# A change to a kernel

A Trainium2 kernel in Tile. Each change is traced through the code before it is run; then its result is given, and at the end why.

## The inputs

From the reference program:

~~~python
D_MODEL = 1024
BATCH = 1
SEQ = 128
DEPTH = 2
DEC_BATCH = 1
DEC_SEQ = 256
PAST_LEN = 128
GRID_W = 64
HEAD_DIM = 64
WIDTH_A = D_MODEL // 2
N_HEADS_A = WIDTH_A // HEAD_DIM
WIDTH_B = D_MODEL // 4
N_GROUPS_B = 4
GROUP_B = WIDTH_B // N_GROUPS_B
WIDTH_C = D_MODEL // 4
N_GROUPS_C = 4
GROUP_C = WIDTH_C // N_GROUPS_C
CHUNK = 128
MIX_WIDTH = WIDTH_A + WIDTH_B + WIDTH_C
PROJ_WIDTH = 3 * WIDTH_A + WIDTH_B + 2 * WIDTH_C
WIN_ROWS_MAX = 8
WIN_COLS = 16
D_FF = ((8 * D_MODEL // 3 + 127) // 128) * 128
N_SUB = 3
EPS = 1e-6
NEG = -1e30
kernel_name = 'hybrid_natten_fnet_gmlp_diffusion_step'
_first_inputs = setup_inputs
_narrow_inputs = setup_inputs
~~~

The reference program's inputs, by name, type and shape:

~~~text
x_prompt: float32 [1, 128, 1024]
x_sample: float32 [1, 256, 1024]
cache_k: float32 [1, 2, 128, 8, 64]
cache_v: float32 [1, 2, 128, 8, 64]
c: float32 [1, 1024]
c_ctx: float32 [1024]
ada_w: float32 [2, 1024, 9216]
ada_b: float32 [2, 9216]
norm_pre: float32 [2, 3, 1024]
norm_post: float32 [2, 3, 1024]
ffn_w_in: float32 [2, 2, 1024, 5632]
ffn_w_out: float32 [2, 2, 2816, 1024]
w_in: float32 [2, 1024, 2304]
w_out: float32 [2, 1024, 1024]
rpb: float32 [2, 8, 15, 31]
gmlp_norm: float32 [2, 4, 64]
gmlp_w: float32 [2, 4, 128, 128]
gmlp_b: float32 [2, 4, 128]
~~~

## The kernel

This version passes the check below.

~~~python
import numpy as np
import concourse.bass as bass
from concourse import mybir
F32 = mybir.dt.float32
F32R = mybir.dt.float32r
AF = mybir.ActivationFunctionType
ALU = mybir.AluOpType
AX = mybir.AxisListType
PSUM = bass.MemoryType.PSUM
P = 128
D = 1024
KT = D // P
LAYERS = 2
TP = 128
TS = 256
T = TP + TS
FF = 2816
FT = FF // P
HEADS = 8
HD = 64
EPS = 1e-6
BIG = 1e30
RANGES = ((0, 0, TP), (1, TP, T))
def fragment(ap, dims, offset=0):
    return bass.AP(tensor=ap.tensor, offset=ap.offset + offset, ap=dims)
HOLD = 5
ADA = 3
AHEAD = 3
GROUP = 4
BY_PE = (0, 1, 3, 5, 7)
def model(nc, tc, a, o):
    from contextlib import ExitStack
    ctx = ExitStack()
    pool = lambda name, bufs=1, **kw: ctx.enter_context(tc.tile_pool(name=name, bufs=bufs, **kw))
    cst = pool("cst")
    wp = pool("wp", 2)
    tp = pool("tp", 2)
    act = pool("act")
    pm = pool("pm", 6, space=PSUM)
    px = pool("px", 2, space=PSUM)
    ctx.enter_context(tc.manual_schedule())
    def load(name, shape, where=cst):
        t = where.tile(shape, F32, name="c_" + name)
        nc.sync.dma_start(out=t, in_=a[name])
        return t
    ones = cst.tile([P, P], F32, name="ones")
    nc.vector.memset(ones, 1.0)
    ccol = load("ccol", [P, KT, 2])
    nc.scalar.activation(ccol, ccol, AF.Silu)
    cb = cst.tile([P, 2, D], F32, name="cb")
    for j in range(2):
        nc.sync.dma_start(out=cb[:, j, :], in_=fragment(a["crow"], [[0, P], [1, D]], j * D))
        nc.scalar.activation(cb[:, j, :], cb[:, j, :], AF.Silu)
    adab = load("ada_b", [P, LAYERS, 9, KT])
    npre = load("norm_pre", [P, LAYERS * 3, KT])
    x = cst.tile([P, KT, T], F32, name="x")
    zero = cst.tile([P, P], F32, name="zero")
    nc.vector.memset(zero, 0.0)
    eps = cst.tile([P, 2], F32, name="eps")
    nc.vector.memset(eps[:, 0:1], EPS)
    nc.vector.memset(eps[:, 1:2], EPS * EPS)
    junk = cst.tile([P, D], F32, name="junk")
    warm = cst.tile([P, 1], F32, name="warm")
    mods = {(l, b): cst.tile([P, KT, 2], F32, name=f"mod{l}_{b}") for l in range(LAYERS) for b in range(9)}
    def ada_load(key, where=wp, **kw):
        l, b, f = key
        w = where.tile([P, D], F32, name="adaw", **(kw or dict(tag="ada", bufs=ADA)))
        nc.sync.dma_start(out=w, in_=a["ada_w"][l, b * KT + f])
        return key, w
    def ada_tail(key, w):
        l, b, f = key
        s = tp.tile([P, 1], F32, tag="s1", name="s1")
        nc.scalar.activation(w, w, AF.Copy, accum_out=s)
        nc.gpsimd.tensor_tensor(out=mods[l, b][:, f, 1:2], in0=s, in1=adab[:, l, b, f:f + 1], op=ALU.add)
    def ada_sum(key, w, share, ctxs=(0, 1)):
        l, b, f = key
        m = mods[l, b]
        for j in [0] if share else ctxs:
            nc.vector.tensor_tensor_reduce(
                out=junk, in0=w, in1=cb[:, j, :], scale=1.0, scalar=adab[:, l, b, f:f + 1],
                op0=ALU.mult, op1=ALU.add, accum_out=m[:, f, j:j + 1])
        if share:
            nc.gpsimd.tensor_tensor(out=w, in0=w, in1=cb[:, 1, :], op=ALU.mult)
    order = [(l, b, f) for l in range(LAYERS) for b in range(9) for f in range(KT)]
    order = [t for t in order if t[0] or t[1] > 1]
    coming, summing, owed, done = [], [], [0], set()
    def need(l, b):
        while (l, b) > (0, 1) and not all((l, b, f) in done for f in range(KT)):
            print("late", l, b)
            ada_some(1)
    def ada_more(n):
        for _ in range(n):
            if order:
                coming.append(ada_load(order.pop(0)))
    def ada_some(n):
        for t in summing:
            ada_tail(*t)
            done.add(t[0])
        owed[0] += n
        n = min(owed[0], 2, len(coming))
        owed[0] -= n
        begin, summing[:] = coming[:n], coming[:n]
        for t in begin:
            coming.remove(t)
            ada_sum(*t, True)
        ada_more(ADA - len(coming) - len(summing))
    def split(hi, lo, src, eng=None):
        nc.scalar.copy(hi, src)
        (eng or nc.vector).tensor_tensor(out=lo, in0=src, in1=hi, op=ALU.subtract)
    stream = []
    for l in range(LAYERS):
        for i in range(2):
            for m in range(FT):
                stream += [(a["ffn_w_in"][l, i, m], D), (a["ffn_w_in"][l, i, FT + m], D)]
            for m in range(KT):
                w = a["ffn_w_out"][l, i, m]
                stream += [(w[:, :1024], 1024), (w[:, 1024:2048], 1024), (w[:, 2048:], 768)]
            if i == 0:
                stream += [(a["w_in"][l, m], D) for m in range(18)] + [(a["w_out"][l, m], D) for m in range(KT)]
    raws, parts_of, at = [], [], [0]
    def load_to(n):
        for src, w in stream[len(raws):n]:
            raw = wp.tile([P, 1024], F32, tag="raw", bufs=AHEAD, name="raw")
            nc.sync.dma_start(out=raw[:, :w], in_=src)
            raws.append(raw)
    def split_to(n, eng=None):
        for i in range(len(parts_of), min(n, len(stream))):
            w = stream[i][1]
            hi = wp.tile([P, 1024], F32R, tag="whi", bufs=HOLD, name="whi")
            lo = wp.tile([P, 1024], F32R, tag="wlo", bufs=HOLD, name="wlo")
            split(hi[:, :w], lo[:, :w], raws[i][:, :w], eng)
            parts_of.append((hi, lo))
            load_to(i + 1 + AHEAD)
    def take(n=1):
        at[0] += n
        split_to(at[0] - n + HOLD)
        return parts_of[at[0] - n:at[0]]
    def mm3(ps, whi, wlo, hhi, hlo, start, stop):
        nc.tensor.matmul(ps, whi, hhi, start=start, stop=False)
        nc.tensor.matmul(ps, whi, hlo, start=False, stop=False)
        nc.tensor.matmul(ps, wlo, hhi, start=False, stop=stop)
    def bank(where=None):
        where = where or pm
        return where.tile([P, 512], F32, tag="mm" if where is pm else "px", name="ps")
    def products(ps, w, parts, ks, first=0, last=None, base=0):
        last = len(parts) - 1 if last is None else last
        whi, wlo = w
        for k in ks:
            s = slice((k - base) * P, (k - base + 1) * P)
            mm3(ps, whi[:, s], wlo[:, s], *parts[k], k == first, k == last)
    def bc(col, n):
        return col.unsqueeze(2).to_broadcast([P, col.shape[1], n])
    def sumsq(ps, sq, start, stop):
        nc.tensor.matmul(ps, ones, sq, start=start, stop=stop)
    def small(name):
        return tp.tile([P, T], F32, tag=name, bufs=1, name=name)
    class Enter:
        def __init__(self, l, s, post):
            self.l, self.s, self.post = l, s, post
            self.A = tp.tile([P, KT, 2], F32, tag="A", name="A")
        def gain(self, k):
            l, s = self.l, self.s
            need(l, 3 * s + 1)
            nc.vector.scalar_tensor_tensor(
                out=self.A[:, k, :], in0=mods[l, 3 * s + 1][:, k, :], scalar=1.0,
                in1=bc(npre[:, l * 3 + s, k], 2), op0=ALU.add, op1=ALU.mult)
        def columns_high(self, k):
            nc.scalar.copy(self.hhi[:, k, T:], mods[self.l, 3 * self.s][:, k, :])
        def columns_low(self, k):
            nc.vector.tensor_tensor(out=self.hlo[:, k, T:], in0=mods[self.l, 3 * self.s][:, k, :],
                                    in1=self.hhi[:, k, T:], op=ALU.subtract)
        def high(self, k):
            for j, b, e in RANGES:
                nc.scalar.activation(self.hhi[:, k, b:e], x[:, k, b:e], AF.Copy, scale=self.A[:, k, j:j + 1])
        def low(self, k):
            for j, b, e in RANGES:
                nc.vector.scalar_tensor_tensor(
                    out=self.hlo[:, k, b:e], in0=x[:, k, b:e], scalar=self.A[:, k, j:j + 1],
                    in1=self.hhi[:, k, b:e], op0=ALU.mult, op1=ALU.subtract)
        def square(self, k):
            if k == 0:
                self.acc = small("accx")
                nc.scalar.activation(self.acc, x[:, k, :], AF.Square)
            else:
                sq = tp.tile([P, T], F32, tag="sq", name="sqx")
                nc.scalar.activation(sq, x[:, k, :], AF.Square)
                nc.gpsimd.tensor_tensor(out=self.acc, in0=self.acc, in1=sq, op=ALU.add)
        def update(self, k, step=None):
            post = self.post
            if step != 1:
                nc.vector.tensor_tensor(out=x[:, k, :], in0=x[:, k, :], in1=post.sy, op=ALU.mult)
            if step != 0:
                nc.vector.tensor_tensor(out=x[:, k, :], in0=x[:, k, :], in1=post.yg[:, k, :], op=ALU.add)
        def factor(self):
            ps = bank(px)[:, :T]
            sumsq(ps, self.acc, True, True)
            r = self.r
            if self.post is None:
                nc.scalar.activation(r, ps, AF.Sqrt, scale=1.0 / D, bias=eps[:, 0:1])
            else:
                nc.vector.scalar_tensor_tensor(out=r, in0=ps, scalar=1.0 / D, in1=r, op0=ALU.mult, op1=ALU.add)
                nc.scalar.activation(r, r, AF.Sqrt)
            nc.vector.reciprocal(r, r)
        def group(self):
            post = self.post
            self.r = small("r")
            self.hhi = act.tile([P, KT, T + 2], F32R, tag="hhi", name="hhi")
            self.hlo = act.tile([P, KT, T + 2], F32R, tag="hlo", name="hlo")
            self.parts = [(self.hhi[:, k, :], self.hlo[:, k, :]) for k in range(KT)]
            if post is None:
                at[0] += GROUP
                ps = [bank() for _ in range(GROUP)]
                with tc.tile_pool(name="st", bufs=1) as sp:
                    tiles = []
                    for f in range(KT):
                        scale = ada_load((0, 1, f), sp, tag="scale", bufs=8)
                        if f in BY_PE:
                            shift = sp.tile([P, KT, P], F32, tag="shift", bufs=8, name="adas")
                            nc.sync.dma_start(out=shift, in_=a["ada_s"][BY_PE.index(f)])
                        else:
                            shift = ada_load((0, 0, f), sp, tag="shift", bufs=8)
                        tiles.append((scale, shift))
                        nc.sync.dma_start(out=x[:, f, :], in_=a["x"][:, f, :])
                        if f < AHEAD:
                            load_to(f + 1)
                    sums = {}
                    def shifts(f):
                        if f in BY_PE:
                            sums[f] = bank(px)[:, 0:2]
                            for k in range(KT):
                                nc.tensor.matmul(sums[f], tiles[f][1][:, k, :], ccol[:, k, :],
                                                 start=k == 0, stop=k == KT - 1)
                    def second(f):
                        fs = slice(f, f + 1)
                        self.low(f)
                        if f in BY_PE:
                            nc.vector.tensor_tensor(out=mods[0, 0][:, f, :], in0=sums[f],
                                                    in1=adab[:, 0, 0, fs].to_broadcast([P, 2]), op=ALU.add)
                        else:
                            ada_tail(*tiles[f][1])
                        self.columns_high(fs)
                        self.columns_low(fs)
                    def group(f):
                        for g in range(min(f + 1, GROUP)):
                            for k in (range(f + 1) if g == f else [f]):
                                products(ps[g][:, :T + 2], parts_of[g], self.parts, [k])
                    shifts(0)
                    shifts(1)
                    for f in range(KT):
                        fs = slice(f, f + 1)
                        self.square(f)
                        split_to(f + 1 if f < 5 else 5, nc.gpsimd)
                        ada_sum(*tiles[f][0], False, [0])
                        if f:
                            second(f - 1)
                        if f not in BY_PE:
                            ada_sum(*tiles[f][1], True)
                        ada_sum(*tiles[f][0], False, [1])
                        self.gain(fs)
                        self.high(f)
                        if f:
                            group(f - 1)
                        if f + 2 < KT:
                            shifts(f + 2)
                    second(KT - 1)
                    self.factor()
                    group(KT - 1)
                ada_more(ADA)
            else:
                w = parts_of[at[0]:at[0] + GROUP]
                at[0] += GROUP
                ps = [bank() for _ in range(GROUP)]
                self.columns_high(slice(0, KT))
                post.std()
                self.update(0)
                self.high(0)
                self.columns_low(slice(0, KT))
                for k in range(KT):
                    if k + 1 < KT:
                        self.update(k + 1, 0)
                    self.low(k)
                    if k + 1 < KT:
                        self.update(k + 1, 1)
                    self.square(k)
                    if k + 1 < KT:
                        self.high(k + 1)
                    if k == 1:
                        split_to(at[0] + 1, nc.gpsimd)
                    if k == 3:
                        nc.scalar.activation(self.r, post.ps, AF.Identity, scale=EPS / D, bias=eps[:, 1:2])
                    for g in range(GROUP):
                        products(ps[g][:, :T + 2], w[g], self.parts, [k])
                        if k == KT - 1:
                            if g == 1:
                                self.factor()
                            if g < 2:
                                split_to(at[0] + 2 + g)
            return ps
        def restore(self):
            post = self.post
            if post is not None:
                nc.vector.reciprocal(post.sy, post.sy)
                for k in range(KT):
                    nc.gpsimd.tensor_tensor(out=x[:, k, :], in0=x[:, k, :], in1=post.sy, op=ALU.mult)
        def biased(self, ps):
            t = tp.tile([P, T], F32, tag="t", bufs=3, name="t")
            b = tp.tile([P, 2], F32, tag="b", bufs=4, name="b")
            nc.vector.tensor_copy(b, ps[:, T:T + 2])
            nc.vector.tensor_tensor(out=t, in0=ps[:, :T], in1=self.r, op=ALU.mult)
            return t, b
    class Post:
        def __init__(self, l, s):
            need(l, 3 * s + 2)
            self.gg = tp.tile([P, KT, 2], F32, tag="gg", name="gg")
            nc.vector.scalar_tensor_tensor(
                out=self.gg, in0=mods[l, 3 * s + 2], scalar=(1.0 if s == 1 else 0.5),
                in1=bc(npost[:, l * 3 + s, :], 2), op0=ALU.mult, op1=ALU.mult)
            self.yg = act.tile([P, KT, T], F32, tag="yg", name="yg")
            self.acc = small("accy")
        def add(self, m, y):
            if m == 0:
                nc.scalar.activation(self.acc, y, AF.Square)
                nc.scalar.activation(warm, self.acc[:, 0:1], AF.Sqrt)
            else:
                sq = tp.tile([P, T], F32, tag="sq", name="sqy")
                nc.scalar.activation(sq, y, AF.Square)
                if m < KT - 1:
                    nc.gpsimd.tensor_tensor(out=self.acc, in0=self.acc, in1=sq, op=ALU.add)
                else:
                    sumsq(self.ps, sq, False, True)
            for j, b, e in RANGES:
                if m < KT - 1:
                    nc.scalar.activation(self.yg[:, m, b:e], y[:, b:e], AF.Copy, scale=self.gg[:, m, j:j + 1])
                else:
                    nc.vector.tensor_scalar_mul(self.yg[:, m, b:e], y[:, b:e], self.gg[:, m, j:j + 1])
        def most(self):
            self.ps = bank(px)[:, :T]
            sumsq(self.ps, self.acc, True, False)
        def std(self):
            self.sy = small("sy")
            nc.scalar.activation(self.sy, self.ps, AF.Sqrt, scale=1.0 / D, bias=eps[:, 0:1])
        def finish(self):
            self.std()
            r = self.sy
            nc.vector.reciprocal(r, r)
            for m in range(KT):
                t = tp.tile([P, T], F32, tag="t", bufs=3, name="t")
                eng = nc.gpsimd if m % 3 == 2 else nc.vector
                eng.tensor_tensor(out=t, in0=self.yg[:, m, :], in1=r, op=ALU.mult)
                eng.tensor_tensor(out=x[:, m, :], in0=x[:, m, :], in1=t, op=ALU.add)
                nc.sync.dma_start(out=o["y"][:, m, :], in_=x[:, m, :])
    def spread(n, i, of):
        return n * (i + 1) // of - n * i // of
    def ffn(l, s, post, ada_in, ada_out, enter, after):
        ps = enter.group()
        with tc.tile_pool(name="ff", bufs=1) as fp:
            ahi = fp.tile([P, FT, T], F32R, name="ahi")
            alo = fp.tile([P, FT, T], F32R, name="alo")
            def leave(m, pg, pu):
                t, bg = enter.biased(pg)
                for j, b, e in RANGES:
                    nc.scalar.activation(t[:, b:e], t[:, b:e], AF.Silu, bias=bg[:, j:j + 1])
                up, bu = enter.biased(pu)
                for j, b, e in RANGES:
                    nc.vector.scalar_tensor_tensor(
                        out=up[:, b:e], in0=up[:, b:e], scalar=bu[:, j:j + 1], in1=t[:, b:e],
                        op0=ALU.add, op1=ALU.mult)
                split(ahi[:, m, :], alo[:, m, :], up, nc.gpsimd)
            pairs = [(0, ps[0], ps[1]), (1, ps[2], ps[3])]
            leave(*pairs[0])
            split_to(at[0] + HOLD - 1)
            for m in range(2, FT):
                leave(*pairs[-1])
                for _ in range(2):
                    w, = take()
                    p = bank()
                    products(p[:, :T + 2], w, enter.parts, range(KT))
                    ps.append(p)
                pairs.append((m, ps[-2], ps[-1]))
                if m == 2:
                    enter.restore()
                ada_some(spread(ada_in, m - 2, FT - 2))
            leave(*pairs[-1])
            parts = [(ahi[:, k, :], alo[:, k, :]) for k in range(FT)]
            post = Post(l, s)
            last = None
            for m in range(KT):
                p = bank()[:, :T]
                for c, (b, e) in enumerate(((0, 8), (8, 16), (16, 22))):
                    w, = take()
                    if c == 1 and m == KT - 1:
                        post.most()
                    products(p, w, parts, range(b, e), base=b)
                    if c == 0 and last is not None:
                        post.add(m - 1, last)
                    if c < 2 and m < KT - 1:
                        ada_some(spread(ada_out, m * 2 + c, 2 * KT - 2))
                last = p
                if m == KT - 2:
                    after()
            post.add(KT - 1, last)
        return post
    def mix(l, post, enter, after):
        ps = enter.group()
        with tc.tile_pool(name="mx", bufs=1) as mp, tc.tile_pool(name="m2", bufs=2) as m2:
            qk = act.tile([P, 8, T], F32, tag="yg", name="qk")
            dft_c = load("dft_c", [P, 2 * P], mp)
            cmask = load("cmask", [P, 2, 64], mp)
            ck = mp.tile([P, 4, P], F32, name="ck")
            nc.sync.dma_start(out=ck, in_=a["cache_k"][l])
            cv = mp.tile([P, 512], F32, name="cv")
            nc.sync.dma_start(out=cv, in_=a["cache_v"][l])
            gw = mp.tile([P, 4, P], F32, name="gw")
            nc.sync.dma_start(out=gw, in_=a["gmlp_w"][l])
            gb = mp.tile([P, 2, P], F32, name="gb")
            for g in range(4):
                nc.sync.dma_start(
                    out=gb[64 * (g % 2):64 * (g % 2) + 64, g // 2, :],
                    in_=fragment(a["gmlp_b"], [[0, 64], [1, P]], (l * 4 + g) * P))
            dft_s = load("dft_s", [P, 2, 2 * TS], mp)
            dft_p = load("dft_p", [P, 2 * TP], mp)
            ut = mp.tile([P, 2, T], F32, name="ut")
            v = mp.tile([P, 3, 512], F32, name="v")
            gv = mp.tile([P, 3, 256], F32, name="gv")
            f1 = mp.tile([P, 3, 2, 2 * P], F32, name="f1")
            ahi = mp.tile([P, 4, T], F32R, name="ahi")
            alo = mp.tile([P, 4, T], F32R, name="alo")
            def bias_of(h):
                raw = m2.tile([P, 6, 64], F32, tag="rpb", name="rpb")
                for half in range(2):
                    nc.sync.dma_start(
                        out=raw[64 * half:64 * half + 64],
                        in_=fragment(a["rpb"], [[1, 64], [31, 6], [1, 64]],
                                     (l * HEADS + h) * 465 + (5 - half) * 31 - 48))
                bias = m2.tile([P, 6, 64], F32, tag="bias", name="bias")
                nc.gpsimd.tensor_tensor(
                    out=bias, in0=raw[:, :, ::-1],
                    in1=cmask[:, 0:1, :].to_broadcast([P, 6, 64]), op=ALU.mult)
                nc.gpsimd.tensor_tensor(
                    out=bias, in0=bias,
                    in1=cmask[:, 1:2, :].to_broadcast([P, 6, 64]), op=ALU.add)
                return bias
            def project():
                w, = take()
                p = bank()
                products(p[:, :T + 2], w, enter.parts, range(KT))
                return p
            def leave(p, out, func):
                t, b = enter.biased(p)
                out = t if out is None else out
                for j, c, e in RANGES:
                    nc.scalar.activation(out[:, c:e], t[:, c:e], func, bias=b[:, j:j + 1])
                return out
            def turn(t):
                ps = bank(px)[:, :T].rearrange("p (t c) -> p t c", t=3)
                for i in range(3):
                    nc.tensor.transpose(ps[:, i, :], t[:, i * P:i * P + P], ident)
                return ps
            GELU, SAME = AF.Gelu_apprx_tanh, AF.Identity
            def channels(c, t):
                for i in range(3):
                    p = bank(px)[:, :2 * P]
                    nc.tensor.matmul(p, t[:, i * P:i * P + P], dft_c, start=True, stop=True)
                    (nc.scalar.copy if i % 2 else nc.vector.tensor_copy)(f1[:, i, c, :], p)
            def normalise():
                g3 = gv.rearrange("p t (g c) -> p (t g) c", g=4)
                mu = m2.tile([P, 12], F32, tag="mu", name="mu")
                var = m2.tile([P, 12], F32, tag="var", name="var")
                nc.vector.tensor_reduce(out=mu, in_=g3, axis=AX.X, op=ALU.add)
                nc.vector.tensor_scalar_mul(mu, mu, 1.0 / HD)
                nc.vector.tensor_tensor(out=g3, in0=g3, in1=bc(mu, HD), op=ALU.subtract)
                gsq = m2.tile([P, 12, HD], F32, tag="pt", name="gsq")
                nc.gpsimd.tensor_tensor(out=gsq, in0=g3, in1=g3, op=ALU.mult)
                nc.vector.tensor_reduce(out=var, in_=gsq, axis=AX.X, op=ALU.add)
                nc.scalar.activation(var, var, AF.Sqrt, scale=1.0 / HD, bias=eps[:, 0:1])
                nc.vector.reciprocal(var, var)
                nc.vector.tensor_tensor(out=g3, in0=g3, in1=bc(var, HD), op=ALU.mult)
            pf0 = project()
            g0 = leave(ps[0], None, GELU)
            g1 = leave(ps[1], None, GELU)
            pf1 = project()
            leave(ps[2], ut[:, 0, :], GELU)
            leave(ps[3], ut[:, 1, :], GELU)
            pk = project()
            nc.scalar.copy(gv[:, :, 0:P], turn(g0))
            nc.scalar.copy(gv[:, :, P:], turn(g1))
            t0 = leave(pf0, None, SAME)
            pq = project()
            channels(0, t0)
            t1 = leave(pf1, None, SAME)
            leave(pk, qk[:, 4, :], SAME)
            normalise()
            bias = [bias_of(0), bias_of(1)]
            pv = project()
            channels(1, t1)
            leave(pq, qk[:, 0, :], SAME)
            enter.restore()
            class Pair:
                def __init__(self, hp):
                    self.hp, self.units, self.pt = hp, {}, {}
                def scores(self, e, t):
                    hp = self.hp
                    rows = slice(64 * e, 64 * e + 64)
                    q = qk[rows, hp, TP + P * t:TP + P * t + P]
                    ps = bank()
                    nc.tensor.matmul(ps[:, :TS], q, qk[rows, 4 + hp, TP:], start=True, stop=True)
                    nc.tensor.matmul(ps[:, TS:T], q, ck[rows, hp, :], start=True, stop=True)
                    if t == 0:
                        nc.tensor.matmul(ps[:, T:], qk[rows, hp, :TP], qk[rows, 4 + hp, :TP], start=True, stop=True)
                    self.units[e, t] = ps
                def softmax(self, e):
                    bias = self.bias[e]
                    ts = []
                    for t in range(2):
                        ps = self.units[e, t]
                        p = m2.tile([P, 512], F32, tag="p", bufs=3, name="p")
                        st = m2.tile([P, 8], F32, tag="st", bufs=3, name="st")
                        ts.append((p, st))
                        nc.vector.tensor_tensor_reduce(
                            out=p[:, :TS], in0=ps[:, :TS], in1=bias[:, 2 - 2 * t:6 - 2 * t, :], scale=-0.125,
                            scalar=3e38, op0=ALU.add, op1=ALU.min, accum_out=st[:, 0:1])
                        nc.vector.tensor_tensor_reduce(
                            out=p[:, TS:T], in0=ps[:, TS:T], in1=zero, scale=-0.125,
                            scalar=st[:, 0:1], op0=ALU.add, op1=ALU.min, accum_out=st[:, 1:2])
                        nc.scalar.activation(p[:, :T], p[:, :T], AF.Exp, scale=-1.0, bias=st[:, 1:2],
                                             accum_out=st[:, 3:4])
                        if t == 0:
                            nc.vector.tensor_tensor_reduce(
                                out=p[:, T:], in0=ps[:, T:], in1=zero, scale=-0.125,
                                scalar=3e38, op0=ALU.add, op1=ALU.min, accum_out=st[:, 2:3])
                            nc.scalar.activation(p[:, T:], p[:, T:], AF.Exp, scale=-1.0, bias=st[:, 2:3],
                                                 accum_out=st[:, 4:5])
                    for t, (p, st) in enumerate(ts):
                        nc.vector.reciprocal(st[:, 5:7 - t], st[:, 3:5 - t])
                        nc.vector.tensor_scalar_mul(p[:, :T], p[:, :T], st[:, 5:6])
                        if t == 0:
                            nc.vector.tensor_scalar_mul(p[:, T:], p[:, T:], st[:, 6:7])
                        self.units[e, t] = p
                def flip(self, e, t):
                    p = self.units[e, t]
                    n = 512 - t * P
                    ptp = bank(px)[:, :n]
                    for c in range(n // P):
                        cs = slice(c * P, c * P + P)
                        nc.tensor.transpose(ptp[:, cs], p[:, cs], ident)
                    if t == 0:
                        self.pt[e] = m2.tile([P, 7, P], F32, tag="pt", name="pt")
                    pt = self.pt[e]
                    nc.scalar.copy(pt[:, t:6:2, :], ptp[:, :T].rearrange("p (c q) -> p c q", c=3))
                    if t == 0:
                        nc.scalar.copy(pt[:, 6, :], ptp[:, T:])
                def values(self, e):
                    if e == 0:
                        self.oacc = bank()[:, :T]
                    rows = slice(64 * e, 64 * e + 64)
                    h = 2 * self.hp + e
                    vs = slice(64 * h, 64 * h + 64)
                    pt, oacc = self.pt[e], self.oacc
                    for c in range(3):
                        vv = v[:, 1 + c, vs] if c < 2 else cv[:, vs]
                        nc.tensor.matmul(oacc[rows, TP:], vv, pt[:, 2 * c:2 * c + 2, :], start=c == 0, stop=c == 2)
                    nc.tensor.matmul(oacc[rows, :TP], v[:, 0, vs], pt[:, 6, :], start=True, stop=True)
                    if e == 1:
                        split(ahi[:, self.hp, :], alo[:, self.hp, :], oacc)
            def tokens(c):
                ps = bank()
                for i in range(4):
                    t, n = i // 2, i % 2
                    nc.tensor.matmul(ps[:, TP:T], f1[:, 1 + t, c, n * P:n * P + P], dft_s[:, t, n * TS:n * TS + TS],
                                     start=i == 0, stop=i == 3)
                for n in range(2):
                    nc.tensor.matmul(ps[:, :TP], f1[:, 0, c, n * P:n * P + P], dft_p[:, n * TP:n * TP + TP],
                                     start=n == 0, stop=n == 1)
                split(ohi[:, c, :], olo[:, c, :], ps[:, :T])
            def gate(c):
                ps = bank()[:, :T]
                for t in range(3):
                    for e in range(2):
                        g = 2 * c + e
                        nc.tensor.matmul(ps[64 * e:64 * e + 64, t * P:t * P + P], gv[:, t, 64 * g:64 * g + 64],
                                         gw[:, g, :], start=True, stop=True)
                sp = m2.tile([P, T], F32, tag="sp", bufs=1, name="sp")
                nc.vector.scalar_tensor_tensor(
                    out=sp.rearrange("p (t q) -> p t q", t=3), in0=ps.rearrange("p (t q) -> p t q", t=3),
                    scalar=gn[:, l, c:c + 1], in1=gb[:, c:c + 1, :].to_broadcast([P, 3, P]),
                    op0=ALU.mult, op1=ALU.add)
                nc.vector.tensor_tensor(out=sp, in0=sp, in1=ut[:, c, :], op=ALU.mult)
                split(ohi[:, 2 + c, :], olo[:, 2 + c, :], sp)
            pair = None
            post = None
            outs = []
            for hp in range(4):
                more = hp < 3
                before, pair = pair, Pair(hp)
                pair.bias = bias
                if before is not None:
                    before.values(1)
                pair.scores(0, 0)
                pair.scores(0, 1)
                tv = leave(pv, None, SAME)
                pair.softmax(0)
                if more:
                    pk = project()
                else:
                    nc.sync.dma_start(out=o["nk"][l], in_=qk[:, 4:8, 0:TP])
                    ohi = act.tile([P, 4, T], F32R, tag="hhi", name="ohi")
                    olo = act.tile([P, 4, T], F32R, tag="hlo", name="olo")
                    halves = [(h[:, k, :], g[:, k, :]) for h, g in ((ohi, olo), (ahi, alo)) for k in range(4)]
                    tokens(0)
                    gate(0)
                    tokens(1)
                    gate(1)
                nc.scalar.copy(v[:, :, hp * P:hp * P + P], turn(tv))
                pair.flip(0, 0)
                pair.scores(1, 0)
                pair.scores(1, 1)
                pair.flip(0, 1)
                pair.softmax(1)
                if more:
                    leave(pk, qk[:, 5 + hp, :], SAME)
                    bias = [bias_of(2 * hp + 2), bias_of(2 * hp + 3)]
                    pq = project()
                else:
                    w3 = take(3)
                    p = bank()[:, :T]
                    products(p, w3[0], halves, range(7))
                    outs.append(p)
                pair.values(0)
                pair.flip(1, 0)
                pair.flip(1, 1)
                if more:
                    leave(pq, qk[:, 1 + hp, :], SAME)
                    pv = project()
                else:
                    p = bank()[:, :T]
                    products(p, w3[1], halves, range(7))
                    outs.append(p)
            nc.sync.dma_start(out=o["nv"][l], in_=v[:, 0, :])
            pair.values(1)
            post = Post(l, 1)
            p = bank()[:, :T]
            products(p, w3[2], halves, range(7))
            outs.append(p)
            for i, p in enumerate(outs):
                products(p, w3[i], halves, [7])
            for m in range(3, KT):
                w, = take()
                p = bank()[:, :T]
                products(p, w, halves, range(2))
                for i in range(3) if m == 3 else [m - 1]:
                    post.add(i, outs[i])
                products(p, w, halves, range(2, 5))
                if m == KT - 1:
                    post.most()
                products(p, w, halves, range(5, KT))
                outs.append(p)
                if m == KT - 2:
                    after()
            post.add(KT - 1, outs[KT - 1])
        return post
    plan = {(0, 0): (30, 20), (0, 2): (24, 16), (1, 0): (22, 12), (1, 2): (8, 0)}
    cur, post = Enter(0, 0, None), None
    load_to(1)
    npost = load("norm_post", [P, LAYERS * 3, KT])
    ident = load("ident", [P, P])
    gn = load("gmlp_norm", [P, LAYERS, 2])
    for l in range(LAYERS):
        for s in range(3):
            coming_in = []
            def after():
                if l < LAYERS - 1 or s < 2:
                    e = Enter(*((l, s + 1) if s < 2 else (l + 1, 0)), None)
                    e.gain(slice(0, KT))
                    coming_in.append(e)
            cur.post = post
            post = mix(l, post, cur, after) if s == 1 else ffn(l, s, post, *plan[l, s], cur, after)
            cur = coming_in[0] if coming_in else None
    post.finish()
    ctx.close()
def host(inputs):
    z = {}
    f = lambda n: np.asarray(inputs[n])
    tiles = lambda w: w.reshape(*w.shape[:-2], w.shape[-2] // P, P, w.shape[-1] // P, P)
    xs = np.concatenate([f("x_prompt")[0], f("x_sample")[0]], 0)
    z["x"] = xs.T.reshape(KT, P, T).transpose(1, 0, 2)
    c2 = np.stack([f("c_ctx"), f("c")[0]])
    z["crow"] = c2.reshape(1, 2 * D)
    z["ccol"] = c2.reshape(2, KT, P).transpose(2, 1, 0)
    z["ada_s"] = f("ada_w")[0, :, :D].reshape(KT, P, KT, P).transpose(2, 1, 0, 3)[[0, 1, 3, 5, 7]]
    z["ada_w"] = f("ada_w").transpose(0, 2, 1).reshape(LAYERS, 9 * KT, P, D)
    z["ada_b"] = f("ada_b").reshape(LAYERS, 9, KT, P).transpose(3, 0, 1, 2)
    z["norm_pre"] = f("norm_pre").reshape(LAYERS * 3, KT, P).transpose(2, 0, 1)
    z["norm_post"] = f("norm_post").reshape(LAYERS * 3, KT, P).transpose(2, 0, 1)
    w = tiles(f("ffn_w_in"))
    z["ffn_w_in"] = w.transpose(0, 1, 4, 3, 2, 5).reshape(LAYERS, 2, 2 * FT, P, D)
    w = tiles(f("ffn_w_out"))
    z["ffn_w_out"] = w.transpose(0, 1, 4, 3, 2, 5).reshape(LAYERS, 2, KT, P, FF)
    order = [16, 17, 14, 15, 12, 13] + [b + h for h in range(4) for b in (4, 0, 8)]
    z["w_in"] = tiles(f("w_in")).transpose(0, 3, 2, 1, 4)[:, order].reshape(LAYERS, 18, P, D)
    w = f("w_out")
    z["w_out"] = tiles(np.concatenate([w[:, 512:], w[:, :512]], 1)).transpose(0, 3, 2, 1, 4).reshape(LAYERS, KT, P, D)
    z["cache_k"] = f("cache_k")[0].reshape(LAYERS, P, 4, P).transpose(0, 3, 2, 1)
    z["cache_v"] = f("cache_v")[0].reshape(LAYERS, P, 512)
    z["rpb"] = f("rpb")[..., ::-1]
    z["gmlp_norm"] = f("gmlp_norm").reshape(LAYERS, 2, P).transpose(2, 0, 1)
    z["gmlp_w"] = f("gmlp_w").transpose(0, 3, 1, 2)
    z["gmlp_b"] = f("gmlp_b")
    z["ident"] = np.eye(P)
    def dft(n):
        k = np.outer(np.arange(n), np.arange(n)) % n
        t = 2 * np.pi * k / n
        return np.cos(t), np.sin(t)
    c, s = dft(TS)
    z["dft_s"] = (np.concatenate([c, -s], 1) / np.sqrt(TS * HD)).reshape(2, P, 2 * TS).transpose(1, 0, 2)
    c, s = dft(TP)
    z["dft_p"] = np.concatenate([c, -s], 1) / np.sqrt(TP * HD)
    c, s = dft(HD)
    z["dft_c"] = np.concatenate([np.kron(np.eye(2), c), np.kron(np.eye(2), s)], 1)
    j = np.arange(64)
    st = np.clip(j - 8, 0, 48)
    m = (j[None] >= st[:, None]) & (j[None] < st[:, None] + 16)
    m = np.concatenate([m, m], 0).astype(np.float32)
    z["cmask"] = np.stack([m * 8, (m - 1) * BIG], 1)
    return {k: np.ascontiguousarray(v, dtype=np.float32) for k, v in z.items()}
OUTS = {"y": (P, KT, T), "nk": (LAYERS, P, 4, P), "nv": (LAYERS, P, 512)}
def kernel(**inputs):
    import concourse.bacc as bacc
    import concourse.tile as tile
    from concourse.bass_utils import run_bass_kernel_spmd
    nc = bacc.Bacc("TRN2", target_bir_lowering=False, num_devices=1)
    z = host(inputs)
    a = {k: nc.dram_tensor(f"in_{k}_dram", v.shape, F32, kind="ExternalInput").ap() for k, v in z.items()}
    o = {k: nc.dram_tensor(f"out_{i}_dram", s, F32, kind="ExternalOutput").ap()
         for i, (k, s) in enumerate(OUTS.items())}
    with tile.TileContext(nc) as tc:
        model(nc, tc, a, o)
    r = run_bass_kernel_spmd(nc, [{f"in_{k}_dram": v for k, v in z.items()}], core_ids=[0]).results[0]
    y, nk, nv = (r[f"out_{i}_dram"] for i in range(3))
    y = np.ascontiguousarray(y.transpose(2, 1, 0).reshape(T, D))
    nk = np.ascontiguousarray(nk.transpose(0, 3, 2, 1).reshape(1, LAYERS, TP, HEADS, HD))
    nv = np.ascontiguousarray(nv.reshape(1, LAYERS, TP, HEADS, HD))
    return y[None, :TP], y[None, TP:], nk, nv
~~~

## The check

Each version is built for the chip and then run in the instruction-level simulator with its race detector on. The run must end, and the outputs must be finite and agree with the reference within bounds. A version can fail by a data race, a semaphore race, a deadlock, NaN or inf, wrong values, a read of memory that it has not written, or a refusal by the build. The simulator fills memory that was never written with NaN and refuses most reads of bytes that still belong to an earlier tile. Tile gives a tile its slot at its first write; tiles of one tag take their slots in the order in which the code first writes them, while other ready work may be reordered; a deadlock over slots is found when the kernel is built.

## Change 1, to the kernel above

~~~diff
--- before.py
+++ after.py
@@ -157,6 +157,7 @@
     class Enter:
         def __init__(self, l, s, post):
             self.l, self.s, self.post = l, s, post
+            self.acc = None
             self.A = tp.tile([P, KT, 2], F32, tag="A", name="A")
         def gain(self, k):
             l, s = self.l, self.s
@@ -178,13 +179,27 @@
                     out=self.hlo[:, k, b:e], in0=x[:, k, b:e], scalar=self.A[:, k, j:j + 1],
                     in1=self.hhi[:, k, b:e], op0=ALU.mult, op1=ALU.subtract)
         def square(self, k):
-            if k == 0:
+            if self.acc is None:
                 self.acc = small("accx")
                 nc.scalar.activation(self.acc, x[:, k, :], AF.Square)
             else:
                 sq = tp.tile([P, T], F32, tag="sq", name="sqx")
                 nc.scalar.activation(sq, x[:, k, :], AF.Square)
                 nc.gpsimd.tensor_tensor(out=self.acc, in0=self.acc, in1=sq, op=ALU.add)
+        def begin(self, post):
+            self.post = post
+            self.x0 = small("accx")
+            y0 = post.yg[:, 0, :]
+            hi, lo = self.y0 = [tp.tile([P, T + 2], F32R, tag="y0" + h, bufs=1, name="y0" + h) for h in "hl"]
+            shift = mods[self.l, 3 * self.s][:, 0, :]
+            for j, b, e in RANGES:
+                A = self.A[:, 0, j:j + 1]
+                nc.scalar.activation(self.x0[:, b:e], x[:, 0, b:e], AF.Copy, scale=A)
+                nc.scalar.activation(hi[:, b:e], y0[:, b:e], AF.Copy, scale=A)
+                nc.vector.scalar_tensor_tensor(out=lo[:, b:e], in0=y0[:, b:e], scalar=A, in1=hi[:, b:e],
+                                               op0=ALU.mult, op1=ALU.subtract)
+            nc.scalar.copy(hi[:, T:], shift)
+            nc.vector.tensor_tensor(out=lo[:, T:], in0=shift, in1=hi[:, T:], op=ALU.subtract)
         def update(self, k, step=None):
             post = self.post
             if step != 1:
@@ -213,7 +228,7 @@
                 with tc.tile_pool(name="st", bufs=1) as sp:
                     tiles = []
                     for f in range(KT):
-                        scale = ada_load((0, 1, f), sp, tag="scale", bufs=8)
+                        scale = ada_load((0, 1, f), sp, tag="scale", bufs=7)
                         if f in BY_PE:
                             shift = sp.tile([P, KT, P], F32, tag="shift", bufs=8, name="adas")
                             nc.sync.dma_start(out=shift, in_=a["ada_s"][BY_PE.index(f)])
@@ -270,28 +285,51 @@
                 w = parts_of[at[0]:at[0] + GROUP]
                 at[0] += GROUP
                 ps = [bank() for _ in range(GROUP)]
-                self.columns_high(slice(0, KT))
+                for g in range(GROUP):
+                    if g == 2:
+                        post.all()
+                    mm3(ps[g][:, :T + 2], w[g][0][:, :P], w[g][1][:, :P], *self.y0, True, False)
                 post.std()
-                self.update(0)
-                self.high(0)
-                self.columns_low(slice(0, KT))
+                t0 = tp.tile([P, T], F32, tag="sq", name="t0")
+                nc.vector.tensor_tensor(out=self.hhi[:, 0, :T], in0=self.x0, in1=post.sy, op=ALU.mult)
+                nc.gpsimd.tensor_tensor(out=t0, in0=self.x0, in1=post.sy, op=ALU.mult)
+                self.columns_high(slice(1, KT))
+                self.update(1)
+                self.high(1)
+                nc.vector.tensor_tensor(out=self.hlo[:, 0, :T], in0=t0, in1=self.hhi[:, 0, :T], op=ALU.subtract)
+                self.columns_low(slice(1, KT))
                 for k in range(KT):
-                    if k + 1 < KT:
+                    if 0 < k < KT - 1:
                         self.update(k + 1, 0)
-                    self.low(k)
-                    if k + 1 < KT:
+                    if k:
+                        self.low(k)
+                    if 0 < k < KT - 1:
                         self.update(k + 1, 1)
-                    self.square(k)
-                    if k + 1 < KT:
+                    if k:
+                        self.square(k)
+                    if 0 < k < KT - 1:
                         self.high(k + 1)
                     if k == 1:
                         split_to(at[0] + 1, nc.gpsimd)
+                    if k == 2:
+                        self.update(0)
+                        self.square(0)
                     if k == 3:
                         nc.scalar.activation(self.r, post.ps, AF.Identity, scale=EPS / D, bias=eps[:, 1:2])
+                    n = T + 2 if k else T
+                    hhi, hlo = self.hhi[:, k, :n], self.hlo[:, k, :n]
+                    ks = slice(k * P, k * P + P)
+                    if k < 2:
+                        for g in range(GROUP):
+                            nc.tensor.matmul(ps[g][:, :n], w[g][0][:, ks], hhi, start=False, stop=False)
+                            nc.tensor.matmul(ps[g][:, :n], w[g][1][:, ks], hhi, start=False, stop=False)
+                        for g in range(GROUP):
+                            nc.tensor.matmul(ps[g][:, :n], w[g][0][:, ks], hlo, start=False, stop=False)
+                        continue
                     for g in range(GROUP):
-                        products(ps[g][:, :T + 2], w[g], self.parts, [k])
+                        mm3(ps[g][:, :n], w[g][0][:, ks], w[g][1][:, ks], hhi, hlo, False, k == KT - 1)
                         if k == KT - 1:
-                            if g == 1:
+                            if g == 0:
                                 self.factor()
                             if g < 2:
                                 split_to(at[0] + 2 + g)
@@ -327,7 +365,7 @@
                 if m < KT - 1:
                     nc.gpsimd.tensor_tensor(out=self.acc, in0=self.acc, in1=sq, op=ALU.add)
                 else:
-                    sumsq(self.ps, sq, False, True)
+                    self.sq = sq
             for j, b, e in RANGES:
                 if m < KT - 1:
                     nc.scalar.activation(self.yg[:, m, b:e], y[:, b:e], AF.Copy, scale=self.gg[:, m, j:j + 1])
@@ -336,10 +374,13 @@
         def most(self):
             self.ps = bank(px)[:, :T]
             sumsq(self.ps, self.acc, True, False)
+        def all(self):
+            sumsq(self.ps, self.sq, False, True)
         def std(self):
             self.sy = small("sy")
             nc.scalar.activation(self.sy, self.ps, AF.Sqrt, scale=1.0 / D, bias=eps[:, 0:1])
         def finish(self):
+            self.all()
             self.std()
             r = self.sy
             nc.vector.reciprocal(r, r)
@@ -397,7 +438,7 @@
                         ada_some(spread(ada_out, m * 2 + c, 2 * KT - 2))
                 last = p
                 if m == KT - 2:
-                    after()
+                    after(post)
             post.add(KT - 1, last)
         return post
     def mix(l, post, enter, after):
@@ -655,7 +696,7 @@
                 products(p, w, halves, range(5, KT))
                 outs.append(p)
                 if m == KT - 2:
-                    after()
+                    after(post)
             post.add(KT - 1, outs[KT - 1])
         return post
     plan = {(0, 0): (30, 20), (0, 2): (24, 16), (1, 0): (22, 12), (1, 2): (8, 0)}
@@ -667,12 +708,12 @@
     for l in range(LAYERS):
         for s in range(3):
             coming_in = []
-            def after():
+            def after(post):
                 if l < LAYERS - 1 or s < 2:
                     e = Enter(*((l, s + 1) if s < 2 else (l + 1, 0)), None)
                     e.gain(slice(0, KT))
+                    e.begin(post)
                     coming_in.append(e)
-            cur.post = post
             post = mix(l, post, cur, after) if s == 1 else ffn(l, s, post, *plan[l, s], cur, after)
             cur = coming_in[0] if coming_in else None
     post.finish()
~~~

### Trace

1. The hunks, in order.
 - `Enter.__init__` sets `self.acc = None`.
 - `square` makes `acc` when it is None.
 - The new `begin` writes `x0` (tag `accx`) and two F32R tiles `[P, T + 2]` (tags `y0h`, `y0l`, bufs=1, pool `tp`). It reads `x`, `yg`, `A` and `mods`.
 - `scale` in pool `st` goes from 8 to 7 buffers.
 - The non-first `group` opens its four banks with `self.y0`, calls `post.all()`, writes `hhi[:, 0, :T]` and `hlo[:, 0, :T]` from `x0*sy`, starts the columns at k=1, defers `update(0)` and `square(0)` to k == 2, reorders the matmuls, and calls `factor` at g == 0.
 - `Post.add` keeps the last square, `all` closes the sum, and `finish` calls `all`.
 - `after(post)` passes the post on, and `cur.post = post` goes.

2. `post` wiring: does anyone read `self.post` too early? The first `Enter` has None and takes the first branch. Every later one gets `begin(post)` inside `after`, before its `group`. `restore` reads the same post. This closes.

3. `begin` at m == 6: are its inputs written? In `ffn`, `post.add(m - 1, last)` has run for 0..5 by then. In `mix`, `add(0..2)` run at m == 3 and `add(5)` at m == 6. So `yg[:, 0, :]` exists. `x[:, 0]` was put back by `enter.restore()` at the start of the stage. `mods[l, 3s]` precedes `mods[l, 3s+1]` in `order`, and `gain` calls `need` on the latter. All inputs have a writer.

4. Tag `accx` has one slot: does `x0` block `acc`? `x0` is read by the vector write of `hhi[:, 0, :T]` and the gpsimd write of `t0`. Both are issued before `square(1)` makes the new `acc`. The current enter's `acc` was last read in its own `factor`, long before `begin`. No cycle arises.

5. Tag `sq` has two slots. The kept `sqy` is read in `all()` at g == 2, before `t0` is made and before any `sqx`. `t0` is consumed before `square(2)`. The order closes this.

6. The px bank of `post.ps`: `most()` starts it with start=True, and `all()` adds with start=False. No px bank is taken between the two in `ffn` or `mix`, and `factor` takes the second slot. The Trainium skill's PSUM page says that a first matmul clears the bits of its own bank and quadrants, so the four `pm` banks leave this sum alone. The accumulation holds.

7. Squares: k=1 makes `acc`, k=2 adds x2 and then x0 after `update(0)`, and k=3..7 add the rest. That is eight terms, with `factor` after `square(7)`. Complete.

8. `scale` with 7 slots: the eighth load waits on the sync queue for the readers of scale 0. These are `ada_sum(*tiles[0][0], ...)` on vector, which need only scale 0, `cb`, `adab`, `junk` and `mods[0, 1]`. Those loads come earlier on sync. Raw 0 is loaded before `group`, raws 1 and 2 at f < 3. No printed line makes scale 0's readers depend on a later sync load, so the queues close no cycle.

9. Operands: the vector and gpsimd additions touch SBUF only. F32R outputs already come from vector and scalar in `low` and `high`. Partition starts are 0. Legal as far as printed.

10. Space: does the growth fit? Bytes per partition, padded to 32.
 - `cst`: 512 ones, 64 ccol, 8192 cb, 576 adab, 192 npre, 12288 x, 512 zero, 32 eps, 4096 junk, 32 warm, 18*64 = 1152 mods, 192 npost, 512 ident, 32 gn. Sum 28384.
 - `wp`: ada 3*4096, raw 3*4096, whi 5*4096, wlo 5*4096. Sum 65536.
 - `tp`: s1 64, A 128, gg 128, b 128, accx 1536, sq 3072, r 1536, t 4608, accy 1536, sy 1536. Sum 14272.
 - `act`: hhi and hlo 8*386*4 = 12352 each, yg 12288. Sum 36992.
 - Together 145184.

11. The Trainium skill's SBUF page gives 224 KiB less 16 KiB of descriptor scratch, about 208 KiB, or 212992 bytes. Before the change, `st` gives 145184 + 65536 = 210720. `ff` holds `ahi` and `alo`, each 22*384*4 = 33792, so 145184 + 67584 = 212768. Both fit, `ff` with 224 bytes to spare, which agrees with the passing version.

12. After the change, `y0h` and `y0l` are 386*4 = 1544 bytes each, 1568 padded, 3136 in all. They sit in `tp`, which stays open throughout. `st` with 8 scales would reach 213856, past the limit. With 7 it reaches 209760 and fits, so the diff's 7 relieves exactly that pool. `ff` does not shrink: 145184 + 3136 + 67584 = 215904, which is 2912 bytes over 212992. Does anything else shrink? `x0` shares `accx` and `t0` shares `sq`, so neither adds nor frees. No other tile is smaller. The pool opened in `ffn` has no room.

13. The remaining place is later reads of `enter.parts`. `self.parts` holds `hhi[:, 0, :]`, which is T+2 columns. In the new branch only `hhi[:, 0, :T]` and `hlo[:, 0, :T]` are written, and the columns start at `slice(1, KT)`. `project()` in `mix` runs `products(p[:, :T + 2], w, enter.parts, range(KT))`, so it reads `hhi[:, 0, T:]`, which nobody wrote in this tile. Its first T columns also lack the `A*yg` part, since no `high(0)` or `low(0)` follows `update(0)`. `ffn` does the same for m ≥ 2. This is a second fault: a read of unwritten bytes, with wrong values behind it.

14. Weighing: the unwritten columns are met only in a kernel that builds. The space fault is met at the build and is certain on every schedule if the limit is 212992, a figure that the 8-to-7 edit in `st` also fits. The forecast is a refusal by the build for lack of SBUF. If the limit were larger, the first failure would be the read of `hhi[:, 0, T:]` in the first `mix`. No route to a pass remains.

Verdict before the run: the build refuses it (chance of passing: 2 in 100).

### Result

The version was refused by the build.

~~~text
ValueError: Not enough space for pool "ff" with 66 kb per partition, max_allocated=0 in MemoryType.SB. There was 63 kb per partition left
  Pool allocated at kernel.py:397
  line 777, in kernel: model(nc, tc, a, o)
  line 720, in model: ctx.close()
~~~

## Trying a fix

Step 12 found this: the 3136 bytes of `y0h` and `y0l` leave 64672 bytes, the message's 63 kb, for the 67584 bytes, 66 kb, of pool "ff". Step 13's unfinished `hhi[:, 0, :]` and `hlo[:, 0, :]` need mending too. Tag `t` is idle from `begin` to `group`.

~~~diff
--- before.py
+++ after.py
@@ -191,5 +191,5 @@
             self.x0 = small("accx")
             y0 = post.yg[:, 0, :]
-            hi, lo = self.y0 = [tp.tile([P, T + 2], F32R, tag="y0" + h, bufs=1, name="y0" + h) for h in "hl"]
+            hi, lo = self.y0 = [tp.tile([P, T + 2], F32R, tag="t", bufs=3, name="y0" + h) for h in "hl"]
             shift = mods[self.l, 3 * self.s][:, 0, :]
             for j, b, e in RANGES:
@@ -294,9 +294,9 @@
                 nc.vector.tensor_tensor(out=self.hhi[:, 0, :T], in0=self.x0, in1=post.sy, op=ALU.mult)
                 nc.gpsimd.tensor_tensor(out=t0, in0=self.x0, in1=post.sy, op=ALU.mult)
-                self.columns_high(slice(1, KT))
+                self.columns_high(slice(0, KT))
                 self.update(1)
                 self.high(1)
                 nc.vector.tensor_tensor(out=self.hlo[:, 0, :T], in0=t0, in1=self.hhi[:, 0, :T], op=ALU.subtract)
-                self.columns_low(slice(1, KT))
+                self.columns_low(slice(0, KT))
                 for k in range(KT):
                     if 0 < k < KT - 1:
@@ -314,4 +314,6 @@
                     if k == 2:
                         self.update(0)
+                        self.high(0)
+                        self.low(0)
                         self.square(0)
                     if k == 3:
~~~

Three `t` slots grow from 1536 to 1568 bytes, so the total with `ff` is 212864 of 212992. Both y0 tiles are read before `biased` takes `t` again. Columns 0 and the full `high(0)` and `low(0)` now serve later products, after the matmuls of k=0. Risks are the 128 bytes of slack, F32 and F32R in one tag, and seven `scale` slots; a pass is likelier than not. Chance of passing: 80 in 100.

The patched version was refused by the build.

~~~text
ValueError: Not enough space for pool "ff" with 66 kb per partition, max_allocated=0 in MemoryType.SB. There was 65.96875 kb per partition left
  Pool allocated at kernel.py:399
  line 779, in kernel: model(nc, tc, a, o)
  line 722, in model: ctx.close()
~~~

### A second try, on top of the first

The run shows that the first try's patch fell short: its place for the y0 tiles was right but its space count was not. The first message's 63 kb is 64512 bytes, 160 fewer than step 12's figures leave. Giving back 3136 bytes makes 67648. Three `t` slots of `[P, T + 2]` take 32 bytes more each, 96 in all, which leaves 67552, the new message's 65.96875 kb. Pool "ff" needs 67584, its 66 kb, so 32 bytes are missing. The repair must free at least that in pools that stay open. Tag `b` has four 32-byte slots, while a `leave` in `ffn` holds two and one in `mix` holds one, so three suffice. Tag `s1` has two, and each tile is consumed within its own `ada_tail`, so one suffices. Together they free 64 bytes.

~~~diff
--- before.py
+++ after.py
@@ -70,5 +70,5 @@
     def ada_tail(key, w):
         l, b, f = key
-        s = tp.tile([P, 1], F32, tag="s1", name="s1")
+        s = tp.tile([P, 1], F32, tag="s1", bufs=1, name="s1")
         nc.scalar.activation(w, w, AF.Copy, accum_out=s)
         nc.gpsimd.tensor_tensor(out=mods[l, b][:, f, 1:2], in0=s, in1=adab[:, l, b, f:f + 1], op=ALU.add)
@@ -345,5 +345,5 @@
         def biased(self, ps):
             t = tp.tile([P, T], F32, tag="t", bufs=3, name="t")
-            b = tp.tile([P, 2], F32, tag="b", bufs=4, name="b")
+            b = tp.tile([P, 2], F32, tag="b", bufs=3, name="b")
             nc.vector.tensor_copy(b, ps[:, T:T + 2])
             nc.vector.tensor_tensor(out=t, in0=ps[:, :T], in1=self.r, op=ALU.mult)
~~~

The space left becomes 67616 bytes against 67584, so "ff" fits with 32 to spare. Every reader of a reused `b` or `s1` slot stands in the code before the next writer, so the waits form no cycle. The remaining risks lie beyond the build's space test: F32 and F32R tiles sharing tag `t`, the eighth `scale` load with seven slots, and the reordered sums in `group`. A pass is likelier than not. Chance of passing: 80 in 100.

The patched version passed the check.

The pass confirms the space count of the second try, seven `scale` slots and mixed types in tag `t`; no run met step 13's fault alone, and the patched version was not run on a chip. The first try's "64672 bytes, the message's 63 kb" is false: 63 kb is 64512, and its "128 bytes of slack" was 32 missing. The patch cures the fault. It gives up one `b` and one `s1` buffer; `bufs=8` for `scale` would fit again.

## Why change 1 failed

The rule is that a pool needs its room beside every pool still open, and `tp` stays open until the end. It comes from the message; the Trainium skill's SBUF page gives the rough limit, about 208 KiB. The message puts the room 160 bytes below the sum of step 12, so the shortage was 3072, not 2912. Before the change the two `y0` tags did not exist, and `ff` fitted with 64 bytes to spare.

On a chip. The build refuses this version, so no program exists and nothing reaches a chip.

The trace in hindsight. The forecast was right, and step 12 decided it, though its margin and step 11's were 160 bytes off: step 11's 224 bytes to spare were 64. Step 12 did not sum `mx` and `m2`: these come to 44544 + 21344 = 65888, which with 148320 makes 214208. That was over as well, by 1376 with the message's limit; it was not reached, since `ff` is met first. The result settles step 14's doubt about the limit. Step 13's second fault, the unwritten `hhi[:, 0, T:]` with wrong values beside it, is real by the code and no run showed it. The patched version lacks it: `columns_high(slice(0, KT))` and `columns_low(slice(0, KT))` write the columns, and `self.high(0)` and `self.low(0)` rewrite the rest at `k == 2`.

To carry over. When a change adds a tag or slots to a pool, or widens its tiles, add up in padded bytes every set of pools that is open together with it, not just the one whose buffers the change trims, and take the room from the message once there is one.
